# A change to a kernel

A Trainium2 kernel in Tile. Each change is traced through the code before it is run; then its result is given, and at the end why.

## The inputs

From the reference program:

~~~python
D_MODEL = 2048
BATCH = 1
SEQ = 512
DEPTH = 1
GRID_W = 64
CTX_LEN = 256
EPS = 1e-6
N_MOD = 6
RW_HEAD_DIM = 64
RW_WIDTH = D_MODEL // 2
RW_HEADS = RW_WIDTH // RW_HEAD_DIM
DECAY_LORA = 64
AAA_LORA = 64
GATE_LORA = 160
LNX_EPS = 64e-5
RW_STATE_COLS = 2 * RW_WIDTH + 2 * DECAY_LORA + 2 * AAA_LORA
RW_COLS = RW_STATE_COLS + RW_WIDTH + GATE_LORA
RET_WIDTH = D_MODEL - RW_WIDTH
RET_HEADS = 8
RET_HEAD_DIM = RET_WIDTH // RET_HEADS
RET_CHUNK = 128
ROPE_BASE = 10000.0
RET_STATE_COLS = 2 * RET_WIDTH
RET_COLS = 4 * RET_WIDTH
P_IN = RW_COLS + RET_COLS
D_MIX = RW_WIDTH + RET_WIDTH
D_FF = 5632
kernel_name = 'hybrid_rwkv7_retention_convglu_dit'
_first_inputs = setup_inputs
~~~

The reference program's inputs, by name, type and shape:

~~~text
x: float32 [1, 512, 2048]
c: float32 [1, 2048]
ctx: float32 [1, 256, 2048]
c_ctx: float32 [2048]
w_ada: float32 [1, 2048, 12288]
b_ada: float32 [1, 12288]
norm_pre_mix: float32 [1, 2048]
norm_post_mix: float32 [1, 2048]
norm_pre_ffn: float32 [1, 2048]
norm_post_ffn: float32 [1, 2048]
w_in: float32 [1, 2048, 7584]
rw_conv: float32 [1, 3, 3488]
rw_w0: float32 [1, 2, 1024]
rw_w_up: float32 [1, 2, 64, 1024]
rw_a0: float32 [1, 2, 1024]
rw_a_up: float32 [1, 2, 64, 1024]
rw_g_up: float32 [1, 160, 1024]
rw_k_k: float32 [1, 1024]
rw_k_a: float32 [1, 1024]
rw_r_k: float32 [1, 16, 64]
rw_lnx_w: float32 [1, 1024]
rw_lnx_b: float32 [1, 1024]
w_out: float32 [1, 2048, 2048]
ffn_w_gate: float32 [1, 2048, 5632]
ffn_w_up: float32 [1, 2048, 5632]
ffn_conv: float32 [1, 3, 3, 5632]
ffn_conv_b: float32 [1, 5632]
ffn_w_down: float32 [1, 5632, 2048]
~~~

## The kernel

This version passes the check below. Parts that the changes do not touch are left out, as marked.

~~~python
import math
from contextlib import ExitStack
from itertools import chain
import numpy as np
import concourse.bass as bass
from concourse import mybir
F32 = mybir.dt.float32
F32R = mybir.dt.float32r
AF = mybir.ActivationFunctionType
ALU = mybir.AluOpType
PSUM = bass.MemoryType.PSUM
DRAM = bass.MemoryType.DRAM
D = 2048
KT = D // 128
L = 512
LC = 256
NP = 8
NH = 8
NF = 44
NQ = 4
FQ = NF // NQ
CDEC = math.exp(-0.5)
T_WD, T_AD, T_K, T_V, T_R, T_G0, T_RK, T_RV, T_RQ, T_RG = 16, 17, 0, 8, 18, 26, 27, 35, 43, 51
PK_K, PK_A, PR_K, PLNW, PLNB, PW0, PA0, PNPRE, PNPOST, PFPRE, PFPOST, PCONV, PFCB, PFCW, PBADA = range(15)
PLEN = [NP, NP, NP, NP, NP, 2 * NP, 2 * NP, KT, KT, KT, KT, 28 * 3, NF, NF * 9, 96]
POFF = np.concatenate([[0], np.cumsum(PLEN)]).tolist()
NPAR = POFF[-1]
TILES = [0, 0, 5, 5, 7, 7, 7, 7, 6, 6, 4]
SRAW = 8
SW = 2
SPART = 9
SADA = 5
LOOK = 2
CTILES = 13
SPANS = [78.0, 90.0, 45.0]
Y = dict(p0=2, p1=1, d0=4, d1=1, d2=2, b=1, s0=0.8, s1=3, s2=2, s3=2, c0=1, c1=1, c2=1.5, c3=1.5, o0=1, o1=1, o2=4)
HEADS = [2, 2]
class Obj:
    pass
def flat(ap):
    return ap.rearrange("p s t -> p (s t)")
def pull(steps, n=None):
    while n is None or n > 0:
        if next(steps, True):
            return
        n = n and n - 1
def drain(steps):
    for _ in steps:
        pass
class Kernel:
    def __init__(self, tc, a, out):
        self.tc, self.nc, self.a, self.out = tc, tc.nc, a, out
        self.es = ExitStack()
    def pool(self, es, name, bufs=1, **kw):
        return es.enter_context(self.tc.tile_pool(name=name, bufs=bufs, **kw))
    def bank(self):
        return self.ps_rw.tile([128, 512], F32, name="bank")
    def gbank(self):
        return self.ps_g.tile([128, 512], F32, name="gbank")
    def obank(self):
        return self.ps_out.tile([128, 512], F32, name="obank")
    def cbank(self):
        return self.ps_c.tile([128, 512], F32, name="bank")
    def t2(self):
        return self.work.tile([128, 520], F32, name="t2", bufs=self.nt2)
    def o2(self):
        return self.work.tile([128, 512], F32, name="o2", bufs=2)
    def t4(self):
        return self.work.tile([128, 1024], F32, name="t4", bufs=2)
    def t1(self):
        return self.work.tile([128, 256], F32, name="t1", bufs=2)
    def sv(self):
        return self.work.tile([128, 2, 2, 128], F32, name="sv", bufs=3)
    def w(self):
        return self.work.tile([128, 256], F32, name="w", bufs=self.nw)
    def part(self, src, pool, bufs, rawp=None):
        nc, w = self.nc, SW if rawp else self.wk
        n, m = src.shape[1:]
        raw = (rawp or self.wp).tile([128, w, 128], F32, name="raw", bufs=SRAW if rawp else self.rbufs)
        nc.sync.dma_start(raw[:, 0:n, 0:m], src)
        hi = pool.tile([128, w, 128], F32R, name="whi", bufs=bufs)
        lo = pool.tile([128, w, 128], F32R, name="wlo", bufs=bufs)
        nc.scalar.copy(hi[:, 0:n, 0:m], raw[:, 0:n, 0:m])
        nc.vector.tensor_tensor(lo[:, 0:n, 0:m], raw[:, 0:n, 0:m], hi[:, 0:n, 0:m].bitcast(F32), op=ALU.subtract)
        return hi[:, :, 0:m], lo[:, :, 0:m]
    def weights(self, src, nk, pool=None):
        for k0 in range(0, nk, self.wk):
            n = min(self.wk, nk - k0)
            hi, lo = self.part(src[:, k0:k0 + n], pool or self.wp, self.wbufs)
            for k in range(n):
                yield k0 + k, hi[:, k], lo[:, k]
    def gemm(self, src, nk, xh, xl):
        m = src.shape[2]
        ps = self.gbank()
        n = xh(0).shape[1]
        o = ps[0:m, 0:n]
        for k, hi, lo in self.weights(src, nk):
            self.nc.tensor.matmul(o, hi, xh(k), start=(k == 0), stop=False)
            self.nc.tensor.matmul(o, hi, xl(k), start=False, stop=False)
            self.nc.tensor.matmul(o, lo, xh(k), start=False, stop=(k == nk - 1))
        return o
    def stream(self, srcs):
# ... lines 103 to 105 left out
        def load():
            src = next(blocks, None)
            if src is not None:
                n, m = src.shape[1:]
                raw = self.wp.tile([128, w, 128], F32, name="raw", bufs=self.rbufs)
                nc.sync.dma_start(raw[:, 0:n, 0:m], src)
                raws.append((raw, n, m))
        def cut():
            if raws:
                raw, n, m = raws.pop(0)
                hi = self.wp.tile([128, w, 128], F32R, name="whi", bufs=self.wbufs)
                lo = self.wp.tile([128, w, 128], F32R, name="wlo", bufs=self.wbufs)
                nc.scalar.copy(hi[:, 0:n, 0:m], raw[:, 0:n, 0:m])
                nc.vector.tensor_tensor(lo[:, 0:n, 0:m], raw[:, 0:n, 0:m], hi[:, 0:n, 0:m].bitcast(F32), op=ALU.subtract)
                parts.append((hi, lo, n, m))
                load()
        for _ in range(self.rbufs):
            load()
        for _ in range(self.wbufs - 1):
            cut()
        while parts:
            hi, lo, n, m = parts.pop(0)
            for k in range(n):
                if k == 1:
                    cut()
                yield hi[:, k, 0:m], lo[:, k, 0:m]
    def split(self, src, hi, lo, bias=None):
        nc = self.nc
        if bias is None:
            nc.scalar.copy(hi, src)
            nc.vector.tensor_tensor(lo, src, hi.bitcast(F32), op=ALU.subtract)
        else:
            nc.scalar.activation(hi, src, AF.Identity, bias=bias)
            nc.vector.scalar_tensor_tensor(lo, src, bias, hi.bitcast(F32), op0=ALU.add, op1=ALU.subtract)
    def par(self, i, n=None):
        return self.prm[:, POFF[i]:POFF[i + 1]]
    def run(self):
        with ExitStack() as es:
            self.cp = self.pool(es, "const")
            self.dr = self.pool(es, "dram", space=DRAM)
            with ExitStack() as esw, ExitStack() as es1, ExitStack() as esx:
# ... lines 147 to 152 left out
                self.lo = [[self.keep.tile([128, n], F32, name=f"{c}{n}") for c in ("tw", "ta")] for n in (LC, L)]
# ... lines 154 to 177 left out
    def mixers(self, es, esw, esx, whole):
# ... lines 179 to 185 left out
        self.wst = self.stream([self.win(t) for ts, _ in ctx + tiles for t in ts])
        steps = [lambda b=b: self.context(b) for b in range(nc_)] + [lambda p=p: self.latent(p) for p in range(NP)]
        for ts, f in ctx[:2]:
            drain(f())
        ctx = ctx[2:]
        esa, ada = ExitStack(), iter(())
        B = steps[0]()
        drain(self.rw_prep(B))
        for i, n in enumerate(TILES):
            last = i == len(TILES) - 1
            if i < 2:
                todo = (ctx[:CTILES], ctx[CTILES:])[i]
            else:
                todo, tiles = (tiles, []) if last else (tiles[:n], tiles[n:])
            n, gone, done = KT * sum(len(ts) for ts, _ in todo), 0, 0.0
            todo = chain.from_iterable(f() for _, f in todo)
            span = SPANS[0] if B.r is None else SPANS[2] if last else SPANS[1]
            nxt = None
            if last:
                work = self.rw_fill(B)
            else:
                nxt = steps[i + 1]()
                work = chain(self.rw_fill(B), self.rw_chain(B))
            for t in work:
                done += t
                while gone < n and gone + 1 <= done / span * n:
                    next(todo)
                    gone += 1
                    if gone % 5 == 0:
                        pull(ada, 1)
            if i == 1:
                drain(todo)
                gone = n
                esx.close()
                ap = self.pool(esa, "ada2", side="right", reuse_waits="tile")
                ada = chain(self.ada_rest(ap, 0, 1, 2), self.ada_rest(ap, 1, 1, 2))
            if not last:
                if i == nc_ - 1:
                    esc.close()
                    self.work, self.nt2 = self.pool(es, "work", reuse_waits="tile"), 8
                    self.nw = 3
                    bw = self.bw = self.pool(es, "batch0", reuse_waits="tile")
                old, B = B, nxt
                work = self.rw_prep(B)
                if old.r is not None:
                    work = chain(work, self.rw_out(old))
                for t in work:
                    done += t
                    while gone < n and gone + 1 <= done / span * n:
                        next(todo)
                        gone += 1
                        if gone % 5 == 0:
                            pull(ada, 1)
            drain(todo)
        pull(ada)
        esa.close()
        px = len(TILES) - 1 - nc_
        esw.close()
        with ExitStack() as es1:
            bws = [bw, self.pool(es1, "batch1", side="right", reuse_waits="tile")]
            self.rp = self.pool(es1, "ret", side="right", reuse_waits="tile")
            self.lp = self.rp
            self.rope, heads = None, 0
            left = NP - px
            for i in range(left):
                drain(self.rw_chain(B))
                old = B
                if i + 1 < left:
                    self.bw = bws[(i + 1) % 2]
                    B = self.latent(px + i + 1)
                    drain(self.rw_prep(B))
                    drain(self.rw_fill(B))
                drain(self.rw_out(old))
                for h in range(HEADS[i]):
                    self.retention(heads, 0)
                    heads += 1
        es.close()
        with ExitStack() as es1:
            self.ps_g = self.pool(es1, "ps_g3", bufs=4, space=PSUM)
            self.ps_rw = self.pool(es1, "ps_r3", bufs=4, space=PSUM)
            self.fp = self.pool(whole, "ffn_h", side="right", reuse_waits="tile")
            self.rope, self.rp = None, self.pool(es1, "ret2", reuse_waits="tile")
            self.oh = [self.fp.tile([128, L], F32R, name=f"hh{k}") for k in range(KT)]
            self.ol = [self.fp.tile([128, L], F32R, name=f"hl{k}") for k in range(KT)]
            for k in range(NP + heads):
                t = self.rp.tile([128, L], F32, name="om", bufs=4)
                self.nc.sync.dma_start(t, self.o_mix[k])
                self.split(t, self.oh[k], self.ol[k])
            for h in range(heads, NH):
                self.retention(h, 1)
    def const(self, name, pool=None, dtype=F32):
        src = self.a[name]
        t = (pool or self.cp).tile(list(src.shape), dtype, name="c_" + name)
        self.nc.sync.dma_start(t, src)
        return t
    def setup(self):
        nc = self.nc
        self.cc = self.const("cc")
        self.prm = self.const("prm")
        self.ident = self.const("ident")
        self.sel = self.const("sel")
        self.ones = self.cp.tile([128, 128], F32, name="ones")
        nc.vector.memset(self.ones, 1.0)
        self.eps = self.cp.tile([128, 1], F32, name="eps")
        nc.vector.memset(self.eps, 1e-6)
        self.sc = self.cp.tile([128, KT, 32], F32, name="sc")
        nc.vector.memset(self.sc, 0.0)
        nc.scalar.activation(self.sc[:, :, 0:2], self.cc, AF.Silu)
        self.s1 = self.cp.tile([128, KT, 2], F32, name="s1")
        self.sh1 = self.cp.tile([128, KT, 2], F32, name="sh1")
        self.mod = self.cp.tile([128, 4, KT], F32, name="mod")
        self.conv_w = self.par(PCONV).rearrange("p (t w) -> p t w", w=3)
        self.states = self.dr.tile([NP, 64, 2, 128], F32, name="states")
        self.kv_c = self.dr.tile([2, NP, 128, LC], F32, name="kv_c")
        self.kvr = self.dr.tile([3, NP, 128, L], F32, name="kvr")
        self.ret_s = self.dr.tile([NH, 128, 2, 128], F32, name="ret_s")
        self.ret_t = self.dr.tile([4, NH, 128, L], F32, name="ret_t")
        self.o_mix = self.dr.tile([KT, 128, L], F32, name="o_mix")
    def rw_setup(self):
        nc, P = self.nc, self.rcon
        self.ident2 = self.const("ident2", P)
        self.ones_blk = self.const("ones_blk", P)
        self.centre = self.const("centre", P)
        self.smask = self.const("smask", P)
        self.cmask = self.const("cmask", P)
        self.rdec = self.const("rdec", P)
        self.k_k, self.k_a, self.r_k = self.par(PK_K), self.par(PK_A), self.par(PR_K)
        self.lnx_w, self.lnx_b = self.par(PLNW), self.par(PLNB)
        self.kah = P.tile([128, NP], F32, name="kah")
        self.kam = P.tile([128, NP], F32, name="kam")
        self.w0h = P.tile([128, 2, NP], F32, name="w0h")
        self.a0h = P.tile([128, 2, NP], F32, name="a0h")
# ... lines 318 to 321 left out
        self.eps12 = P.tile([128, 1], F32, name="eps12")
        nc.vector.memset(self.eps12, 1e-12)
        self.epslnx = P.tile([128, 1], F32, name="epslnx")
        nc.vector.memset(self.epslnx, 64e-5)
        self.sg0 = P.tile([128, L], F32, name="sg0")
        t = P.tile([128, L], F32, name="sg1")
        self.sg1, self.v1 = t[0:32], t
    def ada_block(self, pool, src, tag="ada", bufs=3):
        nc = self.nc
        ps = self.bank()
        for k0 in range(0, KT, 4):
            w = pool.tile([128, 4, 256], F32, name=tag, bufs=bufs)
# ... lines 334 to 338 left out
        t = pool.tile([128, 256], F32, name=tag + "_t", bufs=2)
# ... lines 340 to 344 left out
    def rstd(self, pool, ss, n, width, name):
        nc = self.nc
        r = pool.tile([128, n], F32, name=name)
        nc.scalar.activation(r, ss, AF.Sqrt, scale=1.0 / width, bias=self.eps)
        nc.vector.reciprocal(r, r)
        return r
    def start(self):
        nc, a, sp = self.nc, self.a, self.sp
        xs, rs = [], []
        for pool, name, n, tag in ((self.xc, "ctxT", LC, "cl"), (self.xp, "xT", L, "xl")):
            ps = self.gbank()
            raw = []
            for k in range(KT):
                t = pool.tile([128, n], F32, name=f"{tag}r{k}", tag=f"{tag}{k}")
                nc.sync.dma_start(t, a[name][:, k])
                sq = sp.tile([128, L], F32, name="sq", bufs=2)[:, 0:n]
                nc.scalar.activation(sq, t, AF.Square)
                nc.tensor.matmul(ps[:, 0:n], self.ones, sq, start=(k == 0), stop=(k == KT - 1))
                raw.append(t)
            xs.append(raw)
            rs.append(self.rstd(sp, ps[:, 0:n], n, D, f"r{n}"))
        b = self.par(PBADA).rearrange("p (m k) -> p m k", m=6)
        npre = self.par(PNPRE)
        tiles = (T_WD, T_AD, T_K, T_V)
        pl = [self.gbank() for _ in range(3)] + [self.bank()]
        pc = [self.bank() for _ in range(2)]
        self.xh, self.xl, self.xch, self.xcl = [], [], [], []
        def mod(k):
            pt = self.ada_block(sp, a["ada1"][k], bufs=SADA)
            nc.vector.tensor_scalar(self.sh1[:, k], pt[:, 0:2], b[:, 0, k:k + 1], None, op0=ALU.add)
            t = sp.tile([128, 2], F32, name="sc1", bufs=2)
            nc.vector.tensor_scalar(t, pt[:, 2:4], b[:, 1, k:k + 1], 1.0, op0=ALU.add, op1=ALU.add)
            nc.vector.tensor_scalar(self.s1[:, k], t, npre[:, k:k + 1], None, op0=ALU.mult)
            for i, (pool, n, c, his, los) in enumerate(((self.xc, LC, "c", self.xch, self.xcl), (self.xp, L, "x", self.xh, self.xl))):
                y = sp.tile([128, L], F32, name="y", bufs=2)[:, 0:n]
                nc.vector.scalar_tensor_tensor(y, xs[i][k], self.s1[:, k, 1 - i:2 - i], rs[i], op0=ALU.mult, op1=ALU.mult)
                his.append(pool.tile([128, n], F32R, name=f"{c}h{k}"))
                los.append(pool.tile([128, n], F32R, name=f"{c}l{k}", tag=f"{c}l{k}"))
                self.split(y, his[k], los[k], bias=self.sh1[:, k, 1 - i:2 - i])
        for k in range(LOOK):
            mod(k)
        for k in range(KT):
            if k % SW == 0:
                ws = [self.part(a["w_in"][tile][:, k:k + SW], sp, SPART, sp) for tile in tiles]
            if k + LOOK < KT:
                mod(k + LOOK)
            for i in range(len(tiles)):
                hi, lo = (w[:, k % SW] for w in ws[i])
                for o, xh, xl, first, last in ((pl[i], self.xh[k], self.xl[k], True, True),
                                               (pc[i // 2][:, LC * (i % 2):LC * (i % 2) + LC], self.xch[k], self.xcl[k], i % 2 == 0, i % 2 == 1)):
                    nc.tensor.matmul(o, hi, xh, start=(first and k == 0), stop=False)
                    nc.tensor.matmul(o, hi, xl, start=False, stop=False)
                    nc.tensor.matmul(o, lo, xh, start=False, stop=(last and k == KT - 1))
        for ctx in (True, False):
            for i in range(2):
                self.lora(ctx, i, pc[0][:, LC * i:LC * i + LC] if ctx else pl[i])
            for i in range(2):
                self.rw_store(ctx, i, 0, pc[1][:, LC * i:LC * i + LC] if ctx else pl[2 + i])
    def proj(self, ctx):
        xh, xl = (self.xch, self.xcl) if ctx else (self.xh, self.xl)
        ps = self.gbank()
        for k in range(KT):
            hi, lo = next(self.wst)
            o = ps[0:hi.shape[1], 0:xh[0].shape[1]]
            self.nc.tensor.matmul(o, hi, xh[k], start=(k == 0), stop=False)
            self.nc.tensor.matmul(o, hi, xl[k], start=False, stop=False)
            self.nc.tensor.matmul(o, lo, xh[k], start=False, stop=(k == KT - 1))
            if k < KT - 1:
                yield
        return o
    def win(self, tile):
        return self.a["w_g1"] if tile is None else self.a["w_in"][tile]
    def conv3(self, ps, out, ci):
        nc = self.nc
        m, n = out.shape
        w = self.conv_w[0:m, ci]
        nc.scalar.activation(out, ps, AF.Copy, scale=w[:, 1:2])
        nc.vector.scalar_tensor_tensor(out[:, 1:n], ps[:, 0:n - 1], w[:, 0:1], out[:, 1:n], op0=ALU.mult, op1=ALU.add)
        nc.vector.scalar_tensor_tensor(out[:, 0:n - 1], ps[:, 1:n], w[:, 2:3], out[:, 0:n - 1], op0=ALU.mult, op1=ALU.add)
    def ev(self):
        return self.wp.tile([128, L], F32, name="ev", bufs=2)
    def lora(self, ctx, i, ps):
        nc = self.nc
        n = LC if ctx else L
        dst = self.lo[0 if ctx else 1][i]
        if i == 1:
            self.conv3(ps, dst, T_AD)
        else:
            t = self.ev()[:, 0:n]
            self.conv3(ps, t, T_WD)
            nc.scalar.activation(dst, t, AF.Tanh)
    def rw_store(self, ctx, i, p, ps):
        t = self.ev()[:, 0:(LC if ctx else L)]
        self.conv3(ps, t, (T_K, T_V, T_R)[i] + p)
        self.nc.sync.dma_start(self.kv_c[i, p] if ctx else self.kvr[i, p], t)
    def rw_load(self, ctx, i, groups):
        t = self.work.tile([128, 8, 64], F32, name="kvr"[i])
        for s0, n, p in groups:
            self.nc.sync.dma_start(flat(t[:, s0:s0 + n]), self.kv_c[i, p] if ctx else self.kvr[i, p])
        return t
    def context(self, b):
        B = Obj()
        B.groups = [(0, 4, 2 * b), (4, 4, 2 * b + 1)]
        B.r, B.first, B.own = None, True, True
        B.tw = lambda d, s0, n: self.lo[0][0][64 * d:64 * d + 64]
        B.ta = lambda d, s0, n: self.lo[0][1][64 * d:64 * d + 64]
        return B
    def latent_tiles(self):
        def rw(p, i):
            return ((T_K, T_V, T_R)[i] + p,), lambda: self.rw_proj(False, i, p)
        tiles = [rw(0, 2)] + [((t,), lambda i=i: self.latent_gate(i)) for i, t in enumerate((T_G0, None))]
        tiles += [rw(p, i) for p in range(1, NP) for i in range(3)]
        return tiles + [(((T_RK, T_RV, T_RQ, T_RG)[i] + h,), lambda h=h, i=i: self.latent_ret(h, i)) for h in range(NH) for i in range(4)]
    def context_tiles(self):
        tiles = [((T_K, T_V)[i] + p,) for p in range(1, NP) for i in range(2)]
        tiles = [(t, lambda t=t: self.rw_proj(True, t[0] // NP, t[0] % NP)) for t in tiles]
        return tiles + [((T_RK + h, T_RV + h), lambda h=h: self.ret_context(h)) for h in range(NH)]
    def rw_proj(self, ctx, i, p):
        ps = yield from self.proj(ctx)
        self.rw_store(ctx, i, p, ps)
        yield
    def latent_ret(self, h, i):
        nc = self.nc
        ps = yield from self.proj(False)
        t = self.ev()
        nc.scalar.activation(t, ps, AF.Silu if i == 3 else AF.Copy)
        nc.sync.dma_start(self.ret_t[i, h], t)
        yield
    def latent_gate(self, i):
        nc = self.nc
        m, ci, dst = ((128, T_G0, self.sg0), (32, 27, self.sg1))[i]
        ps = yield from self.proj(False)
        t = self.ev()[0:m]
        self.conv3(ps, t, ci)
        nc.scalar.activation(dst, t, AF.Sigmoid)
        yield
    def latent(self, p):
        B = Obj()
        B.groups = [(0, 8, p)]
        B.own = p % 2 == 0 or self.lp is None
        B.first = False
        B.r = True
        B.tw = lambda d, s0, n: self.lo[1][0][64 * d:64 * d + 64]
        B.ta = lambda d, s0, n: self.lo[1][1][64 * d:64 * d + 64]
        return B
    def ret_context(self, h):
# ... lines 491 to 500 left out
        for c in range(2):
            nc.tensor.transpose(pt[:, c * 128:(c + 1) * 128], k[:, c * 128:(c + 1) * 128], self.ident)
            nc.tensor.transpose(pt[:, (2 + c) * 128:(3 + c) * 128], v[:, c * 128:(c + 1) * 128], self.ident)
        vt = self.ev()[:, 0:256]
        nc.scalar.copy(vt, pt[:, 256:512])
        kt = self.ev()
        for c in range(2):
            for d in range(2):
                nc.vector.tensor_scalar(kt[:, (2 * d + c) * 128:(2 * d + c + 1) * 128], pt[:, c * 128:(c + 1) * 128],
                                        self.rdec[:, h, 2 * d + c:2 * d + c + 1], None, op0=ALU.mult)
        ps = self.obank()
        for d in range(2):
            for c in range(2):
                nc.tensor.matmul(ps[:, d * 128:(d + 1) * 128], kt[:, (2 * d + c) * 128:(2 * d + c + 1) * 128], vt[:, c * 128:(c + 1) * 128],
                                 start=(c == 0), stop=(c == 1))
        s = self.ev()[:, 0:256]
        nc.scalar.copy(s, ps[:, 0:256])
        nc.sync.dma_start(self.ret_s[h].rearrange("p d e -> p (d e)"), s)
    def retention(self, h, wide):
        nc, a, rp = self.nc, self.a, self.rp
        if self.rope is None:
            self.rope = rp.tile([128, 2, L], F32, name="rope")
            nc.sync.dma_start(self.rope, a["rope"])
        def tile(name, n=L, bufs=1 + wide):
            return rp.tile([128, n], F32, name=name, bufs=bufs)
        def ld(i, name, bufs=2):
            t = tile(name, bufs=bufs)
            nc.sync.dma_start(t, self.ret_t[i, h])
            return t
        rot = []
        for i in (2, 0):
            x = ld(i, "rx", 2 + 2 * wide)
            xs = tile("rxs", bufs=2 + 2 * wide)
            for b in range(4):
                o = 32 * (b ^ 1)
                nc.sync.dma_start(xs[32 * b:32 * b + 32], self.ret_t[i, h][o:o + 32])
            y = tile("rot", bufs=2 + 2 * wide)
            nc.vector.tensor_tensor(y, x, self.rope[:, 0], op=ALU.mult)
            t = tile("rtmp")
            nc.gpsimd.tensor_tensor(t, xs, self.rope[:, 1], op=ALU.mult)
            nc.vector.tensor_tensor(y, y, t, op=ALU.add)
            rot.append(y)
        q, k = rot
        v, g = ld(1, "rv"), ld(3, "rg")
        dec = tile("dec", 896, 2)
        nc.sync.dma_start(dec, a["rtab"][h])
        gam = tile("gam")
        nc.sync.dma_start(gam, a["rgam"][h:h + 1].broadcast_to([128, L]))
        st = tile("rst", 256).rearrange("p (d e) -> p d e", d=2)
        nc.sync.dma_start(st, self.ret_s[h])
        pv = self.gbank()
        for c in range(4):
            nc.tensor.transpose(pv[:, c * 128:(c + 1) * 128], v[:, c * 128:(c + 1) * 128], self.ident)
        vt = tile("rvt").rearrange("p (c e) -> p c e", c=4)
        nc.scalar.copy(flat(vt), pv)
        py = self.gbank()
        for c in range(4):
            ps = self.bank()
            nc.tensor.matmul(ps, k[:, c * 128:(c + 1) * 128], q, start=True, stop=True)
            t = tile("prob", bufs=2 + 2 * wide)
            nc.vector.tensor_tensor(t, ps, dec[:, 384 - 128 * c:896 - 128 * c], op=ALU.mult)
            nc.tensor.matmul(py, vt[:, c], t, start=(c == 0), stop=False)
        for d in range(2):
            qd = tile("qd")
            nc.gpsimd.tensor_tensor(qd, q, gam if d == 0 else gam[:, ::-1], op=ALU.mult)
            nc.tensor.matmul(py, st[:, d], qd, start=False, stop=(d == 1))
        sq = tile("rsq" if wide else "rtmp")
        nc.scalar.activation(sq, py, AF.Square)
        pn = self.gbank()
        nc.tensor.matmul(pn, self.ones, sq, start=True, stop=True)
        sd = tile("rsd" if wide else "rx", bufs=2)
        nc.scalar.activation(sd, pn, AF.Sqrt, scale=1.0 / 128, bias=self.eps)
        nc.vector.reciprocal(sd, sd)
        o = tile("ro" if wide else "rxs", bufs=2)
        nc.vector.tensor_tensor(o, py, sd, op=ALU.mult)
        nc.vector.tensor_tensor(o, o, g, op=ALU.mult)
        if wide:
            self.split(o, self.oh[NP + h], self.ol[NP + h])
        else:
            nc.sync.dma_start(self.o_mix[NP + h], o)
    def ada_rest(self, pool, m, nk=2, bufs=3):
        nc = self.nc
        b = self.par(PBADA).rearrange("p (m k) -> p m k", m=6)
        for j in range(KT // 4):
            acc = pool.tile([128, 512], F32, name="adacc", bufs=nk)
            for k0 in range(0, KT, nk):
                w = pool.tile([128, nk, 512], F32, name="adaw", bufs=bufs)
                nc.sync.dma_start(w, self.a["ada2"][m, j, :, k0:k0 + nk])
                for k in range(nk):
                    c = self.sc[:, k0 + k, 0:1]
                    if k0 + k == 0:
                        nc.vector.tensor_scalar(acc, w[:, k], c, None, op0=ALU.mult)
                    else:
                        nc.vector.scalar_tensor_tensor(acc, w[:, k], c, acc, op0=ALU.mult, op1=ALU.add)
                yield False
            ps = self.bank()
            for q in range(4):
                nc.tensor.matmul(ps[:, q:q + 1], acc[:, 128 * q:128 * q + 128], self.ones[:, 0:1], start=True, stop=True)
            nc.vector.tensor_tensor(self.mod[:, m, 4 * j:4 * j + 4], ps[:, 0:4], b[:, 2 + m, 4 * j:4 * j + 4], op=ALU.add)
        o = self.mod[:, m]
        if m == 2:
            nc.vector.scalar_tensor_tensor(o, o, 1.0, self.par(PFPRE), op0=ALU.add, op1=ALU.mult)
        elif m != 1:
            nc.vector.tensor_tensor(o, o, self.par(PNPOST if m == 0 else PFPOST), op=ALU.mult)
    def mix_out(self):
        nc, a, mp = self.nc, self.a, self.mp
        oh, ol = self.oh, self.ol
        acc = mp.tile([128, L], F32, name="acc")
        ys = []
        ada = self.ada_rest(mp, 2)
        for c in range(KT):
            ps = self.gemm(a["w_out"][c], KT, lambda k: oh[k], lambda k: ol[k])
            sq = self.square(mp, ps)
            y = mp.tile([128, L], F32, name=f"y{c}")
            nc.scalar.activation(y, ps, AF.Copy, scale=self.mod[:, 0, c:c + 1])
            if c == 0:
                nc.gpsimd.tensor_copy(acc, sq)
            elif c < KT - 1:
                nc.vector.tensor_tensor(acc, acc, sq, op=ALU.add)
            ys.append(y)
            pull(ada, 3)
        pull(ada)
        ps = self.bank()
        nc.tensor.matmul(ps, self.ones, acc, start=True, stop=False)
        nc.tensor.matmul(ps, self.ones, sq, start=False, stop=True)
        r = self.rstd(mp, ps, L, D, "r1")
        self.x1 = self.dr.tile([KT, 128, L], F32, name="x1")
        ps = self.bank()
        for c in range(KT):
            x = mp.tile([128, L], F32, name="xin", bufs=12) if c < 12 else mp.tile([128, L], F32, name="ht", bufs=3) if c < 14 else mp.tile([128, L], F32, name="sqs", bufs=3)
            nc.sync.dma_start(x, a["xT"][:, c])
            self.scale_add(ys[c], r, x, c)
            nc.sync.dma_start(self.x1[c], ys[c])
            nc.tensor.matmul(ps, self.ones, self.square(mp, ys[c]), start=(c == 0), stop=(c == KT - 1))
        r = self.rstd(mp, ps, L, D, "r2")
        self.hh = [self.fp.tile([128, L], F32R, name=f"hh{k}") for k in range(KT)]
        self.hl = [self.fp.tile([128, L], F32R, name=f"hl{k}") for k in range(KT)]
        first = [(self.gbank(), self.weights(src, KT, pool)) for src, pool in ((a["w_gate"][0], self.wp), (a["w_up_ffn"][0], mp))]
        self.first = [ps for ps, _ in first]
        for c in range(KT):
            t = mp.tile([128, L], F32, name="ht", bufs=3)
            nc.vector.scalar_tensor_tensor(t, ys[c], self.mod[:, 2, c:c + 1], r, op0=ALU.mult, op1=ALU.mult)
            self.split(t, self.hh[c], self.hl[c], bias=self.mod[:, 1, c:c + 1])
            for ps, ws in first:
                k, hi, lo = next(ws)
                nc.tensor.matmul(ps, hi, self.hh[c], start=(c == 0), stop=False)
                nc.tensor.matmul(ps, hi, self.hl[c], start=False, stop=False)
                nc.tensor.matmul(ps, lo, self.hh[c], start=False, stop=(c == KT - 1))
    def square(self, pool, src):
        sq = pool.tile([128, L], F32, name="sqs", bufs=3)
        self.nc.scalar.activation(sq, src, AF.Square)
        return sq
    def scale_add(self, y, r, x, c):
        self.nc.vector.tensor_tensor(y, y, r, op=ALU.mult)
        (self.nc.gpsimd if c % 2 else self.nc.vector).tensor_tensor(y, y, x, op=ALU.add)
    def ffn(self):
        nc, a, qp = self.nc, self.a, self.qp
# ... lines 658 to 660 left out
        for i in range(2):
            gpad = qp.tile([128, 10, 66], F32, name=f"grid{i}")
            nc.gpsimd.memset(gpad, 0.0)
            grids.append(gpad)
        yacc = [qp.tile([128, L], F32, name=f"yf{c}") for c in range(KT)]
        xh, xl = (lambda k: self.hh[k]), (lambda k: self.hl[k])
        ss = qp.tile([128, L], F32, name="ss")
        ada = self.ada_rest(qp, 3, 1, 2)
        for q in range(NQ):
            dh = [qp.tile([128, L], F32R, name=f"dh{j}") for j in range(FQ)]
            dl = [qp.tile([128, L], F32R, name=f"dl{j}") for j in range(FQ)]
            for j in range(FQ):
# ... lines 673 to 676 left out
                acc = qp.tile([128, 8, 64], F32, name="cacc", bufs=2)
                nc.scalar.activation(acc, pg.rearrange("p (r c) -> p r c", c=64), AF.Identity, scale=cw[:, f, 4:5], bias=cb[:, f:f + 1])
                for i in (0, 1, 2, 3, 5, 6, 7, 8):
                    dy, dx = divmod(i, 3)
                    nc.vector.scalar_tensor_tensor(acc, grid[:, dy:dy + 8, dx:dx + 64], cw[:, f, i:i + 1], acc, op0=ALU.mult, op1=ALU.add)
                s = qp.tile([128, L], F32, name="sil", bufs=2)
                nc.scalar.activation(s, flat(acc), AF.Silu)
                pu = self.gemm(a["w_up_ffn"][f], KT, xh, xl) if f else self.first[1]
                hid = qp.tile([128, L], F32, name="hid", bufs=2)
# ... lines 686 to 691 left out
            for c in range(KT):
                ps = self.gemm(a["w_down"][q, c], FQ, lambda k: dh[k], lambda k: dl[k])
                if q == 0:
                    nc.scalar.copy(yacc[c], ps)
                else:
                    nc.vector.tensor_tensor(yacc[c], ps, yacc[c], op=ALU.add)
                if q == NQ - 1:
                    sq = self.square(qp, yacc[c])
                    nc.scalar.activation(yacc[c], yacc[c], AF.Copy, scale=self.mod[:, 3, c:c + 1])
                    if c == 0:
                        nc.gpsimd.tensor_copy(ss, sq)
                    elif c < KT - 1:
                        nc.vector.tensor_tensor(ss, ss, sq, op=ALU.add)
        ps = self.bank()
        nc.tensor.matmul(ps, self.ones, ss, start=True, stop=False)
        nc.tensor.matmul(ps, self.ones, sq, start=False, stop=True)
        r = self.rstd(qp, ps, L, D, "r3")
        for c in range(KT):
            x = self.fp.tile([128, L], F32, name=f"hh{c}")
# ... lines 711 to 713 left out
    def rw_prep(self, B):
        nc, work = self.nc, self.work
        ctx = B.r is None
        B.k, B.v = (self.rw_load(ctx, i, B.groups) for i in range(2))
        if not ctx:
            B.r = self.rw_load(ctx, 2, B.groups)
        B.up = {}
        for s0, n, p in B.groups:
            B.up[p] = work.tile([128, 2, 128], F32, name="up", bufs=2)
            nc.sync.dma_start(B.up[p], self.a["ups"][p, :, 0:2])
        sq = self.t2()
        for s0, n, p in B.groups:
            nc.scalar.activation(sq[:, s0 * 64:(s0 + n) * 64], flat(B.k[:, s0:s0 + n]), AF.Square, scale=self.k_k[:, p:p + 1])
        ps = self.bank()
        yield Y["p0"]
        nc.tensor.matmul(ps, self.ones_blk, sq[:, 0:512], start=True, stop=True)
        n1 = self.t2()
        nc.scalar.activation(n1[:, 0:512], ps, AF.Sqrt, bias=self.eps12)
        n2 = self.t2()
        nc.vector.reciprocal(n2[:, 0:512], n1[:, 0:512])
        B.kkn = work.tile([128, 8, 64], F32, name="kkn")
        for s0, n, p in B.groups:
            nc.vector.scalar_tensor_tensor(flat(B.kkn[:, s0:s0 + n]), flat(B.k[:, s0:s0 + n]),
                                           self.k_k[:, p:p + 1], n2[:, s0 * 64:(s0 + n) * 64], op0=ALU.mult, op1=ALU.mult)
        B.sw, B.sa = [], []
        for d in range(2):
            pz = self.bank()
            for s0, n, p in B.groups:
                nc.tensor.matmul(pz[:, s0 * 64:(s0 + n) * 64], B.up[p][64 * d:64 * d + 64, 0], B.tw(d, s0, n),
                                 start=True, stop=True)
            s = self.t2()
            sv3 = s.rearrange("p (s t) -> p s t", t=65)
            z = 0 if d == 0 else 64
            nc.gpsimd.memset(sv3[:, :, z:z + 1], 0.0)
            sv = sv3[:, :, 1 - d:65 - d]
            for s0, n, p in B.groups:
                nc.scalar.activation(sv[:, s0:s0 + n], pz[:, s0 * 64:(s0 + n) * 64].rearrange("p (s t) -> p s t", t=64),
                                     AF.Tanh, bias=self.w0h[:, d, p:p + 1], scale=0.5)
            nc.vector.tensor_scalar(sv, sv, 1.0, None, op0=ALU.add)
            B.sw.append(s)
            yield Y["p1"]
            pz = self.bank()
            for s0, n, p in B.groups:
                nc.tensor.matmul(pz[:, s0 * 64:(s0 + n) * 64], B.up[p][64 * d:64 * d + 64, 1], B.ta(d, s0, n),
                                 start=True, stop=True)
            a = self.t2()
            for s0, n, p in B.groups:
                nc.scalar.activation(a[:, s0 * 64:(s0 + n) * 64], pz[:, s0 * 64:(s0 + n) * 64], AF.Tanh, bias=self.a0h[:, d, p:p + 1], scale=0.5)
            B.sa.append(a)
            yield Y["p1"]
    def rw_fill(self, B):
        nc, work = self.nc, self.work
        ctx = B.r is None
        B.rt = self.bw.tile([128, 2, 8, 128], F32, name="rt")
        B.vt = B.rt[0:64, 0] if ctx else self.bw.tile([128, 8, 128], F32, name="vt")[64:128]
        pv = self.bank()
        for j in range(4):
            nc.tensor.transpose(pv[:, j * 128:(j + 1) * 128], flat(B.v[:, 2 * j:2 * j + 2]), self.ident)
        pvv = pv.rearrange("p (j c) -> p j c", c=128)
        nc.vector.tensor_copy(B.vt[:, 1::2], pvv[64:128])
        nc.scalar.copy(B.vt[:, 0::2], pvv[0:64])
        B.xa, B.bkt = [], []
        B.nt = work.tile([128, 16, 64], F32, name="nt") if B.own else self.lp.tile([128, 16, 64], F32, name="nt1")
        B.lc = self.bw.tile([64, 8, 2, 2], F32, name="lc")
        B.kd = None
        for d in range(2):
            yield from self.rw_dir(B, d)
        if not ctx:
            yield from self.rw_bonus(B)
        yield from self.rw_solve(B)
    def rw_bonus(self, B):
        nc, p = self.nc, B.groups[0][2]
        bt = B.kd[:, 0:512]
        nc.vector.scalar_tensor_tensor(bt, bt, self.r_k[:, p:p + 1], flat(B.r), op0=ALU.mult, op1=ALU.mult)
        yield Y["b"]
        pb = self.bank()
        nc.tensor.matmul(pb, self.ones_blk, bt, start=True, stop=True)
        nc.vector.tensor_tensor(bt, pb, flat(B.v), op=ALU.mult)
    def rw_dir(self, B, d):
        nc, work = self.nc, self.work
        ctx = B.r is None
        c = self.t2()
        s = B.sw[d]
# ... lines 797 to 800 left out
        lam, ilam = self.t2(), self.t2()
        nc.scalar.activation(lam, c, AF.Exp, scale=-CDEC / 2)
        nc.scalar.activation(ilam, c, AF.Exp, scale=CDEC / 2)
        lv, iv = lam.rearrange("p (s t) -> p s t", t=65), ilam.rearrange("p (s t) -> p s t", t=65)
        linc, lprev = lv[:, :, 1 - d:65 - d], lv[:, :, d:64 + d]
        iinc = iv[:, :, 1 - d:65 - d]
        lend = lv[:, :, 64] if d == 0 else lv[:, :, 0]
        for s0, n, p in B.groups:
            o = B.lc[:, s0:s0 + n, d] if d == 0 else B.lc[:, s0:s0 + n, d][:, ::-1]
            for h in range(2):
                nc.gpsimd.tensor_copy(o[:, :, h], lend[64 * h:64 * h + 64, s0:s0 + n])
        a = B.sa[d]
        u = self.t2()
        for s0, n, p in B.groups:
            sl = slice(s0 * 64, (s0 + n) * 64)
            nc.scalar.activation(u[:, sl], a[:, sl], AF.Identity, scale=self.kah[:, p:p + 1], bias=self.kam[:, p:p + 1])
        kd = self.lp.tile([128, 512], F32, name="kd", bufs=2) if self.lp and d == 0 else self.t2()
        kdv = kd[:, 0:512].rearrange("p (s t) -> p s t", t=64)
        nc.vector.tensor_tensor(kd[:, 0:512], u[:, 0:512], flat(B.k), op=ALU.mult)
        if not ctx:
            if d == 0:
                B.kd = kd
            else:
                nc.gpsimd.tensor_tensor(B.kd[:, 0:512], B.kd[:, 0:512], kd[:, 0:512], op=ALU.add)
        bk = (self.lp or self.work).tile([128, 1024], F32, name="bk" if self.lp else "t4", bufs=1 if self.lp else 2).rearrange("p (s c) -> p s c", c=128)
        nc.vector.tensor_tensor(bk[:, :, 64:128], kdv, iinc, op=ALU.mult)
# ... lines 827 to 829 left out
        W = 64 if ctx else 128
        xa = self.bw.tile([128, 8, 2, W], F32, name=f"xa{d}")
        B.xa.append(xa)
        own = xa[:, :, 0]
        nc.vector.tensor_tensor(own[:, :, 0:64], B.kkn, lprev, op=ALU.mult)
        if not ctx:
            nc.vector.tensor_tensor(own[:, :, 64:128], B.r, linc, op=ALU.mult)
        bkt = self.bw.tile([128, 8, 128], F32, name=f"bkt{d}")
        B.bkt.append(bkt)
        for q in range(2):
            yield Y["d0"] if q == 0 else Y["d1"]
            pt = self.bank()
            for j in range(4):
                nc.tensor.transpose(pt[:, j * 128:(j + 1) * 128], bk[:, 4 * q + j], self.ident)
            nc.scalar.copy(flat(bkt[:, 4 * q:4 * q + 4]), pt)
        nc.vector.tensor_copy(xa[0:64, :, 1], xa[64:128, :, 0])
# ... lines 846 to 881 left out
        B.tt = B.rt.rearrange("p d s (h c) -> p d (s h) c", h=2)
# ... lines 883 to 907 left out
    def rw_chain(self, B):
        nc, work = self.nc, self.work
        ctx = B.r is None
        if not ctx:
            B.yb = work.tile([128, 8, 128], F32, name="yb")
        cur = {}
        def load(st, slots, first):
            sv = self.sv()
            for d in range(2):
                nc.gpsimd.tensor_copy(sv[64:128, :, d], B.vt[:, slots[d]][:, None, :].broadcast_to([64, 2, 128]))
            return sv
# ... lines 919 to 979 left out
    def rw_out(self, B):
        nc = self.nc
        p = B.groups[0][2]
        bank = self.obank
        up = self.work.tile([128, 2, 128], F32, name="upg")
        nc.sync.dma_start(up, self.a["ups"][p, :, 2:4])
        py = bank()
        for c in range(8):
            nc.tensor.matmul(py[:, c * 64:(c + 1) * 64], B.yb[:, c], self.ident2, start=True, stop=True)
        y = self.o2()
        nc.scalar.copy(y, py)
        yield Y["o0"]
        pc = bank()
        nc.tensor.matmul(pc, self.centre, y, start=True, stop=True)
        sd = self.o2()
        nc.scalar.activation(sd, pc, AF.Square)
        nc.scalar.copy(y, pc)
        yield Y["o1"]
        pvar = bank()
        nc.tensor.matmul(pvar, self.ones_blk, sd, start=True, stop=True)
        nc.scalar.activation(sd, pvar, AF.Sqrt, scale=1.0 / 64, bias=self.epslnx)
        nc.vector.reciprocal(sd, sd)
        nc.vector.scalar_tensor_tensor(y, y, self.lnx_w[:, p:p + 1], sd, op0=ALU.mult, op1=ALU.mult)
        nc.vector.scalar_tensor_tensor(y, y, self.lnx_b[:, p:p + 1], B.kd[:, 0:512], op0=ALU.add, op1=ALU.add)
        yield Y["o2"]
        pg = bank()
        nc.tensor.matmul(pg, up[:, 0], self.sg0, start=True, stop=False)
        nc.tensor.matmul(pg, up[0:32, 1], self.sg1, start=False, stop=True)
        nc.vector.tensor_tensor(y, y, pg, op=ALU.mult)
        nc.sync.dma_start(self.o_mix[p], y)
def _constants():
# ... lines 1011 to 1026 left out
    for d, (s, t) in enumerate(((i[:, None], i[None]), (i[None], i[:, None]))):
        cm[:, d, 0:64] = np.tile(s < t, (2, 1))
        cm[:, d, 64:] = np.tile(s <= t, (2, 1))
# ... lines 1030 to 1052 left out
    def cols(w):
        k, n = w.shape
        return np.ascontiguousarray(w.reshape(k // 128, 128, n // 128, 128).transpose(2, 1, 0, 3))
    def vec(v):
        return v.reshape(-1, 128).T
# ... lines 1058 to 1086 left out
def kernel(**inputs):
# ... lines 1088 to 1093 left out
    aps = {k: nc.dram_tensor(k, v.shape, mybir.dt.from_np(v.dtype), kind="ExternalInput").ap() for k, v in arrays.items()}
    out = nc.dram_tensor("out", (128, KT, L), F32, kind="ExternalOutput").ap()
# ... lines 1096 to 1100 left out
~~~

## The check

Each version is built for the chip and then run in the instruction-level simulator with its race detector on. The run must end, and the outputs must be finite and agree with the reference within bounds. A version can fail by a data race, a semaphore race, a deadlock, NaN or inf, wrong values, a read of memory that it has not written, or a refusal by the build. The simulator fills memory that was never written with NaN and refuses most reads of bytes that still belong to an earlier tile. Tile gives a tile its slot at its first write; tiles of one tag take their slots in the order in which the code first writes them, while other ready work may be reordered; a deadlock over slots is found when the kernel is built.

## Change 1, to the kernel above

~~~diff
--- before.py
+++ after.py
@@ -32,9 +32,10 @@
 SADA = 5
 LOOK = 2
 CTILES = 13
-SPANS = [78.0, 90.0, 45.0]
+SPANS = [78.0, 90.0, 45.0, 45.0, 70.0, 14.0]
+LAG = 8
 Y = dict(p0=2, p1=1, d0=4, d1=1, d2=2, b=1, s0=0.8, s1=3, s2=2, s3=2, c0=1, c1=1, c2=1.5, c3=1.5, o0=1, o1=1, o2=4)
-HEADS = [2, 2]
+HEADS = [3, 3]
 class Obj:
     pass
 def flat(ap):
@@ -47,6 +48,16 @@
 def drain(steps):
     for _ in steps:
         pass
+def merge(streams):
+    at = [0.0] * len(streams)
+    left = list(range(len(streams)))
+    while left:
+        i = min(left, key=lambda j: at[j])
+        t = next(streams[i][0], None)
+        if t is None:
+            left.remove(i)
+        else:
+            at[i] += t / streams[i][1]
 class Kernel:
     def __init__(self, tc, a, out):
         self.tc, self.nc, self.a, self.out = tc, tc.nc, a, out
@@ -248,17 +259,16 @@
             self.rope, heads = None, 0
             left = NP - px
             for i in range(left):
-                drain(self.rw_chain(B))
                 old = B
+                streams = [(chain(self.rw_chain(old), self.rw_out(old)), SPANS[3])]
                 if i + 1 < left:
                     self.bw = bws[(i + 1) % 2]
                     B = self.latent(px + i + 1)
-                    drain(self.rw_prep(B))
-                    drain(self.rw_fill(B))
-                drain(self.rw_out(old))
-                for h in range(HEADS[i]):
-                    self.retention(heads, 0)
-                    heads += 1
+                    streams.append((chain(self.rw_prep(B), self.rw_fill(B)), SPANS[4]))
+                if HEADS[i]:
+                    streams.append((chain.from_iterable([self.retention(heads + h, 0) for h in range(HEADS[i])]), SPANS[5] * HEADS[i]))
+                    heads += HEADS[i]
+                merge(streams)
         es.close()
         with ExitStack() as es1:
             self.ps_g = self.pool(es1, "ps_g3", bufs=4, space=PSUM)
@@ -271,8 +281,8 @@
                 t = self.rp.tile([128, L], F32, name="om", bufs=4)
                 self.nc.sync.dma_start(t, self.o_mix[k])
                 self.split(t, self.oh[k], self.ol[k])
-            for h in range(heads, NH):
-                self.retention(h, 1)
+            todo = [self.retention(h, 1) for h in range(heads, NH)]
+            merge([(chain.from_iterable(todo[0::2]), 1), (chain([LAG], chain.from_iterable(todo[1::2])), 1)])
     def const(self, name, pool=None, dtype=F32):
         src = self.a[name]
         t = (pool or self.cp).tile(list(src.shape), dtype, name="c_" + name)
@@ -541,6 +551,7 @@
             nc.vector.tensor_tensor(y, y, t, op=ALU.add)
             rot.append(y)
         q, k = rot
+        yield 2
         v, g = ld(1, "rv"), ld(3, "rg")
         dec = tile("dec", 896, 2)
         nc.sync.dma_start(dec, a["rtab"][h])
@@ -553,31 +564,48 @@
             nc.tensor.transpose(pv[:, c * 128:(c + 1) * 128], v[:, c * 128:(c + 1) * 128], self.ident)
         vt = tile("rvt").rearrange("p (c e) -> p c e", c=4)
         nc.scalar.copy(flat(vt), pv)
-        py = self.gbank()
-        for c in range(4):
+        qd = []
+        for d in range(2):
+            qd.append(tile("qd" if wide else "rxs", bufs=2))
+            nc.gpsimd.tensor_tensor(qd[d], q, gam if d == 0 else gam[:, ::-1], op=ALU.mult)
+        yield 1
+        def score(c):
             ps = self.bank()
             nc.tensor.matmul(ps, k[:, c * 128:(c + 1) * 128], q, start=True, stop=True)
             t = tile("prob", bufs=2 + 2 * wide)
             nc.vector.tensor_tensor(t, ps, dec[:, 384 - 128 * c:896 - 128 * c], op=ALU.mult)
-            nc.tensor.matmul(py, vt[:, c], t, start=(c == 0), stop=False)
+            return t
+        py = self.gbank()
+        t = score(0)
+        yield 1
+        for c in range(4):
+            nx = score(c + 1) if c < 3 else None
+            yield 1
+            for n in range(4):
+                nc.tensor.matmul(py[:, n * 128:(n + 1) * 128], t[:, n * 128:(n + 1) * 128], vt[:, c], start=(c == 0 and n == 0), stop=False)
+            t = nx
         for d in range(2):
-            qd = tile("qd")
-            nc.gpsimd.tensor_tensor(qd, q, gam if d == 0 else gam[:, ::-1], op=ALU.mult)
-            nc.tensor.matmul(py, st[:, d], qd, start=False, stop=(d == 1))
-        sq = tile("rsq" if wide else "rtmp")
-        nc.scalar.activation(sq, py, AF.Square)
-        pn = self.gbank()
-        nc.tensor.matmul(pn, self.ones, sq, start=True, stop=True)
-        sd = tile("rsd" if wide else "rx", bufs=2)
-        nc.scalar.activation(sd, pn, AF.Sqrt, scale=1.0 / 128, bias=self.eps)
-        nc.vector.reciprocal(sd, sd)
-        o = tile("ro" if wide else "rxs", bufs=2)
-        nc.vector.tensor_tensor(o, py, sd, op=ALU.mult)
-        nc.vector.tensor_tensor(o, o, g, op=ALU.mult)
+            for n in range(4):
+                nc.tensor.matmul(py[:, n * 128:(n + 1) * 128], qd[d][:, n * 128:(n + 1) * 128], st[:, d], start=False, stop=(d == 1 and n == 3))
+        y = tile("ry" if wide else "rtmp").rearrange("p (n e) -> p n e", n=4)
+        ss = tile("rss", 4, 2)
+        for n in range(4):
+            nc.scalar.activation(y[:, n], py[:, n * 128:(n + 1) * 128], AF.Square, accum_out=ss[:, n:n + 1])
+        nc.scalar.activation(ss, ss, AF.Sqrt, scale=1.0 / 128, bias=self.eps)
+        nc.vector.reciprocal(ss, ss)
+        for n in range(4):
+            nc.scalar.activation(y[:, n], py[:, n * 128:(n + 1) * 128], AF.Copy, scale=ss[:, n:n + 1])
+        yield 3
+        po = self.gbank()
+        for n in range(4):
+            nc.tensor.transpose(po[:, n * 128:(n + 1) * 128], y[:, n], self.ident)
+        o = tile("ro", bufs=2) if wide else g
+        nc.vector.tensor_tensor(o, po, g, op=ALU.mult)
         if wide:
             self.split(o, self.oh[NP + h], self.ol[NP + h])
         else:
             nc.sync.dma_start(self.o_mix[NP + h], o)
+        yield 1
     def ada_rest(self, pool, m, nk=2, bufs=3):
         nc = self.nc
         b = self.par(PBADA).rearrange("p (m k) -> p m k", m=6)
~~~

### Trace

1. The hunks, in order.
 - Constants: `SPANS` grows to six entries, `LAG = 8` is new and `HEADS` becomes `[3, 3]`.
 - `merge` is new and advances the stream with the smallest normalised time.
 - `mixers` tail: `rw_chain(old)` + `rw_out(old)`, `rw_prep(B)` + `rw_fill(B)` and three heads are interleaved. Pools from which they take tiles are work, batch0/1, ret and the PSUM pools.
 - Wide phase: the remaining heads run in two merged streams.
 - `retention` becomes a generator. `qd` moves up and uses tag `rxs` when narrow. Scores are pipelined by one. `py` is [query, e] instead of [e, query]. The norm uses `accum_out` into `rss` [128,4], then four transposes into `po`. The narrow output is written over `g`.

2. Counts. `TILES` has 11 entries. `context(b)` covers pairs 2b and 2b+1, so eight pairs suggest `nc_ = 4`; its line is left out. Then `px = 6` and `left = 2`, which agrees with two `HEADS` entries. Narrow heads are 0..2 and 3..5, and the wide heads are 6 and 7. `range(NP + heads)` reloads k = 0..13 from `o_mix`, and the wide heads write `oh[14]` and `oh[15]`. All 16 entries are covered.

3. Is lazy evaluation a trap? The retention list is a list comprehension, so `heads + h` is evaluated before `heads += HEADS[i]`. `rw_chain(old)` and `rw_prep(B)` bind their arguments at the call. `self.bw` is read when `rw_fill(7)` runs, and it is then `bws[1]`, as set before the merge. `self.rp` is read on the first `next`, inside the right phase. The printed part of `rw_chain` takes only `work`, `self.sv()` and fields of B. Lines 919 to 979 are left out.

4. Does `merge` drop a stream early? It drops one only when `next` gives None. Every printed yield is a number, and the main loop already does `done += t` on the rw generators. `chain([LAG], ...)` yields 8 once. All streams are exhausted before `merge` returns, so no store is lost.

5. Rope. The first retention of each phase writes `self.rope`. In the wide phase, stream 0 goes first at [0,0] and creates it. Stream 1 starts with 8, so head 6 advances through 2, 3, 4, 5, 6, 7, 8, and the tie at 8 picks index 0, giving 11. Head 7 starts after head 6 has issued its `py` chain and `y`. Tags of two buffers (`rv`, `rg`, `dec`, `gam`, `rst`, `rvt`, `qd`, `ry`, `rss`, `ro`, `rtmp`) meet only two heads, one slot each except `qd`, which needs two per head, and `rtmp`, which is written twice per head. Head 7's `qd` come after head 6's `qd` readers in the code, so slots free without a cycle. `rot` and `prob` have four slots.

6. Narrow slots. `rxs` has two buffers, written in the order xs(k), xs(q), qd[0], qd[1]. Each `xs` has its last reader, the GpSimd multiply, before its slot is needed. The next head's `xs` waits for the `qd` matmuls, which are earlier in the same stream. Could `rtmp` with one buffer block? The order is t, t, y, and each t is read by the add before the next write. `prob` has two: score(1) takes the second, mm(0) frees the first, then score(2) takes it. No hold reaches forward.

7. Is an accumulating bank broken by the start flags? Only `c == 0 and n == 0` starts. The Trainium skill's PSUM page says a first matmul clears the bits of the whole 2 KiB bank on the written quadrants, and a later matmul without the flag overwrites where the bit is clear. The lhsT slice has 128 columns, so all four quadrants are covered. n = 1, 2, 3 at c = 0 therefore overwrite, and c = 1..3 and both d add. All matmuls into `py` write one bank of one tile, so Tile keeps them in the order of the code on TensorE's queue, and TensorE matmuls complete in program order. `start()` uses the same scheme in the halves of `pc`.

8. The algebra. `ps` is [s, query]. `t[:, n]` as lhsT against `vt[:, c]` [s, e] gives [query, e]. `qd[d][:, n]` [dk, query] against `st[:, d]` [dk, e] gives the same layout. In the old form these operands were swapped, so the result is the exact transpose. `gam` still multiplies along query before the contraction. Summing over s blocks c = 0..3 is unchanged.

9. The norm. The old code summed squares over the e partitions with `self.ones`; the new one sums 128 squares along the free e for each query. `scale=1.0 / 128` with `self.eps` is kept. `ss` columns 0..3 are each written by `accum_out` before the Sqrt reads them. ScalarE may read PSUM and has an accumulator output, and a [128,1] scale with `AF.Copy` already occurs in `conv3`. The squares in `y` are then overwritten slice by slice by the scaled copies, so no stale square reaches the transpose.

10. `po`. Each transpose turns [query, e] into [e, query] in column block n, matching `g` as [e, t]. `nc.vector.tensor_tensor(o, po, g)` has one PSUM input and one SBUF input, which is legal. With `o = g` the write is elementwise in place at identical addresses, and the DMA reads it afterwards under Tile's tracking. GpSimd touches only `q`, `gam` and `qd`, all in SBUF.

11. PSUM pressure in `gbank`. `pv`, `py` and `po` come in turn. `po` is first written after `y` has taken everything from `py`, whereas old `pn` had to coexist with `py`. No rw stream uses `gbank`. The wide phase has four `gbank` slots for two heads.

12. SBUF size. The narrow pool loses tag `qd` and gains the tiny `rss`. The wide pool loses `rsq` and `rsd` and gains `ry` and `rss`. Growth is not a concern.

13. The rw overlap: does `rw_fill(7)` take a slot that `rw_chain(6)` still needs? Pair 6 owns work `nt`; pair 7 has `own` False and takes `nt1` from `self.lp`. `rt`, `vt`, `xa`, `bkt` and `lc` of 7 are in batch1. `kd` d=0 and `bk` of 7 are in `self.lp`. Tags `k`, `v`, `r` and `kkn` of 6 were last read in its fill, already issued. `yb` of 7 is first written in the next merge, after `rw_out(6)`.

14. `t2` has eight slots. During 7's dir 0, old kd, sw[1], sa[0], sa[1], c, lam, ilam and u make eight, once sw[0] is free after the scan (a left-out line). The passing order also ran prep and fill before `rw_out(6)` with that kd held, so the peak is the same unless the chain takes `t2`. The `w`, `t4` and `bank` uses in `rw_solve` and `rw_chain` are left out; a mutual hold across yields cannot be shown or excluded.

15. DRAM order. `ret_t`, `ret_s` and `kvr` were all written before the merge, by the drained tiles or `start()`. `o_mix` is written by the narrow heads and `rw_out` and read in the wide phase, a true dependency that Tile tracks.

16. Weighing. No certain fault emerges. The riskiest new access is the transposed `py` group with a single start; the bank-wide clear with `start=(c == 0 and n == 0)` closes it. The residual risk is a slot cycle between the left-out parts of chain and solve. The forecast is that the version passes.

Verdict before the run: it passes the check (chance of passing: 77 in 100).

### Result

The version passed the check.

## Why change 1 passed

A near version produced NaN or inf:

~~~text
NonfiniteError: o_mix_92 has 65536 nan elements, 100%
~~~

From that version to this one:

~~~diff
--- before.py
+++ after.py
@@ -36,5 +36,5 @@
 LAG = 8
 Y = dict(p0=2, p1=1, d0=4, d1=1, d2=2, b=1, s0=0.8, s1=3, s2=2, s3=2, c0=1, c1=1, c2=1.5, c3=1.5, o0=1, o1=1, o2=4)
-HEADS = [2, 2]
+HEADS = [3, 3]
 class Obj:
     pass
@@ -267,5 +267,5 @@
                     streams.append((chain(self.rw_prep(B), self.rw_fill(B)), SPANS[4]))
                 if HEADS[i]:
-                    streams.append((chain.from_iterable(self.retention(heads + h, 0) for h in range(HEADS[i])), SPANS[5] * HEADS[i]))
+                    streams.append((chain.from_iterable([self.retention(heads + h, 0) for h in range(HEADS[i])]), SPANS[5] * HEADS[i]))
                     heads += HEADS[i]
                 merge(streams)
~~~

The easiest place to break was the choice of heads for the new retention streams. `retention` is now a generator, and `heads += HEADS[i]` runs before `merge(streams)` advances anything. The passing line builds a list, `[self.retention(heads + h, 0) for h in range(HEADS[i])]`, so `heads + h` is fixed first: heads 0, 1, 2, then 3, 4, 5. Every `o_mix[NP + h]` read by `for k in range(NP + heads)` has been written.

The near version passed a bare generator expression to `chain.from_iterable`. Python evaluates its `heads + h` as each item is pulled, after the increment. With `HEADS = [2, 2]` it ran heads 2, 3, then 4, 5, and never 0 or 1. The wide phase reads `o_mix` entries 0 to 11, so entries 8 and 9 had no writer. The message, "o_mix_92 has 65536 nan elements, 100%", fits one whole [128, 512] entry of unwritten DRAM, since 128 × 512 = 65536. It does not print the index; entry 8 is likely, being read first. The rule is Python's late evaluation, from the code; NaN in unwritten memory comes from the check.

The transposed accumulation also holds: only `start=(c == 0 and n == 0)` clears the bank's bits, as the PSUM page requires for one group sharing a bank.

On a chip. No chip run of this version is shown, and a pass in the simulator leaves that open.

The trace in hindsight. The forecast was right. Step 3 decided it: the list comprehension takes `heads + h` before the increment, and step 2 counts all 16 entries covered.

Step 4's "Every printed yield is a number" is false: `proj` and `rw_proj` have a bare `yield`, which gives None. Neither is in a merged stream.

Step 6's "in the order xs(k), xs(q)" is false: `for i in (2, 0)` takes q first, then k. The slot argument stands.

Step 10's "GpSimd touches only `q`, `gam` and `qd`" is false: `nc.gpsimd.tensor_tensor(t, xs, self.rope[:, 1], op=ALU.mult)` is also in `retention`. Those operands are in SBUF too, so the conclusion stands.

Step 2's `nc_ = 4` was inferred. Step 11's "No rw stream uses `gbank`", and steps 13 and 14 on what the chain and solve hold, rested partly on left-out lines. The pass settles that no slot cycle arises there in the build.

To carry over. When calls become lazy generators, check when each argument is evaluated against any later update of the variable: a list fixes `heads + h` at once, a generator expression reads it as each item is pulled.
